# A change to a kernel

A Trainium2 kernel in Tile for eight cores. Each change is traced through the code before it is run; then its result is given, and at the end why.

## The inputs

From the reference program:

~~~python
D_MODEL = 2048
BATCH = 1
SEQ = 512
DEPTH = 1
GRID_W = 64
MIX_WIDTH = D_MODEL
MLA_HEADS = 8
MLA_NOPE = 128
MLA_ROPE = 64
MLA_V = 128
MLA_Q_RANK = 512
MLA_KV_RANK = 256
ROPE_THETA = 10000.0
NA_HEADS = 8
NA_HEAD_DIM = 128
NA_ROWS_MAX = 8
NA_COLS = 16
D_FF = 4 * D_MODEL
Q_BLOCK = 128
NORM_EPS = 1e-6
MLA_WIDTH = MLA_HEADS * MLA_V
NA_WIDTH = NA_HEADS * NA_HEAD_DIM
MLA_QK = MLA_NOPE + MLA_ROPE
IN_COLS = MLA_Q_RANK + MLA_KV_RANK + MLA_ROPE + 3 * NA_WIDTH
kernel_name = "hybrid_mla_natten_sqrelu_block"
_drawn_inputs = setup_float32
def setup_float32(seed: int = 0) -> dict:
    key = jax.random.key(0)
    ks = jax.random.split(key, 20)
    f32 = jnp.float32
    def nrm(k, shape, scale):
        return jax.random.normal(k, shape, f32) * scale
    def gain(k, n):
        return 1.0 + 0.02 * jax.random.normal(k, (DEPTH, n), f32)
    return {
        "x": jax.random.normal(ks[0], (BATCH, SEQ, D_MODEL), f32),
        "attn_norm_g": gain(ks[1], D_MODEL),
        "w_in": nrm(ks[2], (DEPTH, D_MODEL, IN_COLS), D_MODEL ** -0.5),
        "q_norm_g": gain(ks[3], MLA_Q_RANK),
        "w_uq": nrm(ks[4], (DEPTH, MLA_Q_RANK, MLA_HEADS * MLA_QK), MLA_Q_RANK ** -0.5),
        "kv_norm_g": gain(ks[5], MLA_KV_RANK),
        "w_ukv": nrm(ks[6], (DEPTH, MLA_KV_RANK, MLA_HEADS * (MLA_NOPE + MLA_V)), MLA_KV_RANK ** -0.5),
        "na_rpb": nrm(ks[7], (DEPTH, NA_HEADS, 2 * NA_ROWS_MAX - 1, 2 * NA_COLS - 1), 0.5),
        "mla_out_norm_g": gain(ks[8], MLA_WIDTH),
        "na_out_norm_g": gain(ks[9], NA_WIDTH),
        "w_out": nrm(ks[10], (DEPTH, MIX_WIDTH, D_MODEL), MIX_WIDTH ** -0.5),
        "mlp_norm_g": gain(ks[11], D_MODEL),
        "w_ff1": nrm(ks[12], (DEPTH, D_MODEL, D_FF), D_MODEL ** -0.5),
        "w_ff2": nrm(ks[13], (DEPTH, D_FF, D_MODEL), (1.5 * D_FF) ** -0.5),
        "final_norm_g": 1.0 + 0.02 * jax.random.normal(ks[14], (D_MODEL,), f32),
    }
def setup_float32(seed=0):
    import zlib
    import numpy as np
    out = dict(_drawn_inputs(seed))
    spreads = {}
    factors = {'q_norm_g': 5.861,
     'kv_norm_g': 3.314,
     'mla_out_norm_g': 5.713,
     'na_out_norm_g': 5.424,
     'mlp_norm_g': 4.31,
     'final_norm_g': 2.8}
    for name, (base, spread) in spreads.items():
        noise = np.random.default_rng([zlib.crc32(name.encode()), seed]).standard_normal(out[name].shape)
        drawn = base * np.exp(spread * noise) if base else spread * noise
        out[name] = __import__('jax').numpy.asarray(drawn.astype(out[name].dtype))
    for name, factor in factors.items():
        out[name] = (out[name] * factor).astype(out[name].dtype)
    return out
def setup_inputs():
    return {k: jnp.asarray(v).astype(jnp.bfloat16) for k, v in setup_float32(0).items()}
~~~

## The kernel

This version passes the check below. Parts that the changes do not touch are left out, as marked.

~~~python
import numpy as np
import ml_dtypes
import concourse.bass as bass
from concourse import mybir
BF = mybir.dt.bfloat16
F32 = mybir.dt.float32
ACT = mybir.ActivationFunctionType
ALU = mybir.AluOpType
AX = mybir.AxisListType
ALL = ("core_a", "core_b", "hbm")
EPS = 1e-6
NEG = -1e30
# ... lines 13 to 24 left out
def _constants():
    bf = ml_dtypes.bfloat16
    p = np.arange(128)
    ident = np.eye(128)
    flip = ((p[:, None] // 64 == p[None, :] // 64) & (p[:, None] % 64 + p[None, :] % 64 == 63)) * 1.0
    half = 32
    inv = 10000.0 ** (-np.arange(half, dtype=np.float64) / half)
    ang = inv[:, None] * np.arange(512)[None, :]
    cos64 = np.concatenate([np.cos(ang)] * 2, 0)
    sin64 = np.concatenate([np.sin(ang)] * 2, 0)
    cs = np.concatenate([cos64, sin64], 0)
    cos2 = np.concatenate([cos64, cos64], 0)
    sin2 = np.concatenate([sin64, sin64], 0)
    dup = np.zeros((128, 128))
    rot = np.zeros((128, 128))
    for m in range(128):
        k = m % 64
        dup[k, m] = 1.0
        if k < 32:
            rot[32 + k, m] = -1.0
        else:
            rot[k - 32, m] = 1.0
    u = p % 64
    c = 63 - u
    start = np.clip(c - 8, 0, 48)
    cp = np.arange(64)
    inw = (cp[None, :] >= start[:, None]) & (cp[None, :] < start[:, None] + 16)
    m01 = inw * 1.0
    mneg = np.where(inw, 0.0, NEG)
    sel = np.zeros((128, 64))
    for q in range(128):
# ... lines 56 to 70 stand in the diff
    out = outs[0]
    ident_np, pack_np = _constants()
# ... lines 73 to 81 stand in the diff
    from contextlib import ExitStack
    def after(dma, other):
        tc.add_manual_dep(
            dma.ins, other.ins.name, mybir.DependencyInfo(mybir.DependencyClass.Sync, mybir.DependencyReason.DATA), reason="turn"
        )
    with ExitStack() as es:
        per = es.enter_context(tc.sbuf_pool(name="per", bufs=1))
        work = es.enter_context(tc.sbuf_pool(name="work", bufs=2))
        psA = es.enter_context(tc.psum_pool(name="psA", bufs=1))
        psS = es.enter_context(tc.psum_pool(name="psS", bufs=3))
        psT = es.enter_context(tc.psum_pool(name="psT", bufs=1))
        es.enter_context(tc.manual_schedule())
        arena = es.enter_context(tc.sbuf_pool(name="arena", bufs=1))
        def at(kb, shape, dt, name):
            return arena.tile(shape, dt, name=name, tag=name, offset=kb * 1024)
# ... lines 97 to 101 left out
        def turn():
            turns[0] ^= 1
            return tpp[:, turns[0], :]
        ident = per.tile([128, 128], BF, name="ident")
        pack = per.tile([128, NPK], BF, name="pack")
        off = 0
        pk = {}
        for n, wd in PACK:
            pk[n] = pack[:, off : off + wd]
            off += wd
        warm = at(40, [128, 512], BF, "warm")
        nc.vector.memset(warm[:], 0.0)
        ones = per.tile([128, 128], BF, name="ones")
        nc.vector.memset(ones[:], 1.0)
        eps = per.tile([128, 1], F32, name="eps")
# ... lines 117 to 128 stand in the diff
        x2r = [per.tile([128, 8, 64], BF, name=f"x2r{h}") for h in range(2)]
        xss_all = per.tile([128, 8, 4], F32, name="xss_all")
# ... lines 131 to 137 stand in the diff
        T2 = per.tile([128, 14, 64], BF, name="T2")
        T2r = per.tile([128, 468], BF, name="T2r")
# ... lines 140 to 146 stand in the diff
            nc.scalar.activation(dst, src, ACT.Ln, bias=eps[:] if bias is None else bias, scale=1.0 / n)
# ... lines 148 to 164 stand in the diff
        nc.gpsimd.memset(rp[:], 0.0)
        nc.gpsimd.dma_start(out=rp[:, 48 : 48 + 465], in_=ins["na_rpb"][0, 0].rearrange("a b -> (a b)").rearrange("(o f) -> o f", o=1))
        nc.gpsimd.dma_start(out=rpb_d[:, :], in_=rp[:])
        def load_in(dst, col, lo, hi):
            return nc.sync.dma_start(
# ... lines 170 to 212 stand in the diff
                inc = cc.remote_dma_broadcast_einops(dst[:], src, remote_sem=sem, repeat=pat)
            else:
                inc = cc.remote_dma_broadcast_einops(dst[:], src, remote_sem=sem, rearrange=rearrange)
# ... lines 216 to 230 stand in the diff
            if gate is not None:
                after(d, gate)
            if len(seq) >= depth:
# ... lines 234 to 240 stand in the diff
        for r2_ in range(2):
            base = rpb_d[:, :]
            src = bass.AP(tensor=base.tensor, offset=(1 - r2_) * 31, ap=[[1, 64], [1, 468]])
# ... lines 244 to 257 stand in the diff
        qT = per.tile([128, 512], BF, name="qT")
        kT = per.tile([128, 512], BF, name="kT")
        nv = per.tile([128, 4, 128], BF, name="nv")
        qacc = psA.tile([128, 512], F32, name="qacc", tag="A1")
# ... lines 262 to 365 stand in the diff
            nc.vector.tensor_reduce(nm[:], sps[:], AX.X, ALU.max, negate=True)
            P = work.tile([128, 512], BF, name="P", bufs=3)
            sm = work.tile([128, 1], F32, name="sm", bufs=4)
            if scale is None:
                nc.scalar.activation(P[:], sps[:], ACT.Exp, bias=nm[:], accum_out=sm[:])
            else:
                nc.vector.tensor_tensor(nm[:], nm[:], scale, ALU.mult)
                nc.scalar.activation(P[:], sps[:], ACT.Exp, bias=nm[:], scale=scale, accum_out=sm[:])
            Pt[key] = (P, sm)
        def S_m(i):
            sps = psS.tile([128, 512], F32, name="sps", tag="S")
            nc.tensor.matmul(sps[:], qn[:, i * 128 : (i + 1) * 128], kn[:], start=True, stop=False)
            nc.tensor.matmul(sps[:], qr[:, i * 128 : (i + 1) * 128], krope[:], start=False, stop=True)
            softmax(sps, ("m", i), scale=rq[:, 0, i : i + 1])
        def S_n(i):
            sps = psS.tile([128, 512], F32, name="sps", tag="S")
            nc.tensor.matmul(sps[:], pk["flip"], T2[:, 6 - 2 * i : 14 - 2 * i, :].rearrange("p a b -> p (a b)"), start=True, stop=False)
            nc.tensor.matmul(sps[:], qT[:, i * 128 : (i + 1) * 128], kT[:], start=False, stop=True)
            softmax(sps, ("n", i))
        def B(kind, i):
            P, sm = Pt[kind, i]
            rs = work.tile([128, 1], F32, name="rs")
            nc.vector.reciprocal(rs[:], sm[:])
            nc.vector.tensor_scalar(P[:], P[:], rs[:], None, ALU.mult)
        def Tr(kind, i):
            P, sm = Pt.pop((kind, i))
            PT = PTm if kind == "m" else PTn
            tp = turn()
            for k in range(4):
                nc.tensor.transpose(tp[:, k * 128 : (k + 1) * 128], P[:, k * 128 : (k + 1) * 128], ident[:])
            nc.scalar.copy(PT[:, :, i * 128 : (i + 1) * 128], tp.rearrange("p (k q) -> p k q", k=4))
        sqs = {}
        def PV(kind, h, tag):
            v, PT, g, dst = (mv, PTm, gT[:, 24:25], a_all[h]) if kind == "m" else (nv, PTn, gT[:, 25:26], n_all[h])
            ops = psA.tile([128, 256], F32, name=f"{kind}ps", tag=tag)
            for k in range(4):
                nc.tensor.matmul(ops[:], v[:, k, :], PT[:, k, h * 256 : h * 256 + 256], start=k == 0, stop=k == 3)
            oT = per.tile([128, 256], BF, name=f"{kind}T{h}")
            nc.vector.tensor_scalar(oT[:], ops[:], g, None, ALU.mult)
            sq = per.tile([128, 256], BF, name=f"{kind}sq{h}")
            nc.scalar.activation(sq[:], ops[:], ACT.Square)
            sqs[kind, h] = sq
            return bcast(dst, oT[:])
        def Row(kind, h):
            dst = (ass_all if kind == "m" else nss_all)[h]
            sps = psS.tile([128, 256], F32, name="sps", tag="S")
            nc.tensor.matmul(sps[0:1, :], ones[:, 0:1], sqs[kind, h][:], start=True, stop=True)
            row = per.tile([1, 256], BF, name=f"{kind}row{h}")
            nc.vector.tensor_copy(row[:], sps[0:1, :])
            bcast(dst, row[:], "R p f -> S (R p) f")
        def vproj(lo, hi):
            for k in range(lo, hi):
                for t in range(4):
                    nc.tensor.matmul(vacc[:, t * 128 : (t + 1) * 128], xT[:, k, t * 128 : (t + 1) * 128], wqkv[2][:, k, :], start=(k == 0 and t == 0), stop=(k == 15 and t == 3), skip_group_check=True)
        def row_rms(rows, name):
            bps = psS.tile([128, 256], F32, name="sps", tag="S")
            nc.tensor.matmul(bps[:], ones[0:8, :], rows[:], start=True, stop=True)
            r = per.tile([128, 256], F32, name=name)
            inv_rms(r[:], bps[:], 1024)
            return r
        def wide(r):
            return r[:].unsqueeze(1).broadcast_to([128, 2, 256])
        def out_a(h, tag):
            psa = psA.tile([128, 2, 256], F32, name="psa", tag=tag)
            for m in range(2):
                for k in range(8):
                    nc.tensor.matmul(psa[:, m, :], wo[:, k, m * 128 : (m + 1) * 128], a_all[h][:, k, :], start=k == 0, stop=k == 7)
            return psa
        def base_x(h, psa, rab):
            t1 = work.tile([128, 2, 256], F32, name="t1")
            nc.vector.tensor_tensor(t1[:], psa[:], wide(rab), ALU.mult)
            b_ = at(40 + 2 * h, [128, 2, 256], F32, f"bx{h}")
            nc.vector.tensor_tensor(b_[:], t1[:], xTo[:, :, h * 256 : (h + 1) * 256], ALU.add)
            g_ = at(44 + 2 * h, [128, 2, 256], F32, f"gx{h}")
            for m in range(2):
                nc.scalar.activation(g_[:, m, :], b_[:, m, :], ACT.Copy, scale=gT[:, 26 + m : 27 + m])
            return b_, g_
        def norm_n(h):
            rnb = row_rms(nss_all[h], f"rnb{h}")
            rng = at(36 + 2 * h, [128, 2, 256], F32, f"rng{h}")
            for m in range(2):
                nc.vector.tensor_scalar(rng[:, m, :], rnb[:], gT[:, 26 + m : 27 + m], None, ALU.mult)
            return rnb, rng
        def out_n(h, tags, rng):
# ... lines 450 to 452 left out
            for m in range(2):
                ps = psA.tile([128, 256], F32, name="psn", tag=tags[m])
                for k in range(8):
                    nc.tensor.matmul(ps[:], wo[:, 8 + k, m * 128 : (m + 1) * 128], n_all[h][:, k, :], start=k == 0, stop=k == 7)
                t2 = work.tile([128, 256], F32, name="t2")
                nc.vector.tensor_tensor(t2[:], ps[:], rng[:, m, :], ALU.mult)
                nc.vector.tensor_tensor(x2g[:, m, :], t2[:], gx[h][:, m, :], ALU.add)
                sent.append(bcast(x2T[h][m], x2g[:, m, :]))
                psn.append(ps)
            return psn, sent[1]
        x2qs = []
        x2bs = []
        def own_x2(h, psn, rnb):
            t1 = work.tile([128, 2, 256], F32, name="t1")
            for m in range(2):
                nc.vector.tensor_tensor(t1[:, m, :], psn[m][:], rnb[:], ALU.mult)
            x2b = per.tile([128, 8, 2, 2, 16], BF, name=f"x2b{h}")
            x2q = per.tile([128, 2, 256], BF, name=f"x2q{h}")
            r4 = lambda ap: ap.rearrange("p (t s j) -> p t s j", t=2, s=8)
            for m in range(2):
                ov = x2b[:, :, m, :, :].rearrange("p s t j -> p t s j")
                nc.vector.tensor_tensor(ov, r4(t1[:, m, :]), r4(bx[h][:, m, :]), ALU.add)
                nc.scalar.activation(r4(x2q[:, m, :]), ov, ACT.Square)
# ... lines 476 to 511 stand in the diff
        Tr("n", 0)
        vproj(11, 13)
        B("n", 1)
        S_n(3)
# ... lines 516 to 523 stand in the diff
        PV("n", 0, "A0")
        Tr("n", 3)
        psa0 = out_a(0, "A1")
        Row("n", 0)
        PV("n", 1, "A3")
        rab1 = row_rms(ass_all[1], "rab1")
        psa1 = out_a(1, "A2")
        load_w1(1)
        bx[0], gx[0] = base_x(0, psa0, rab0)
        Row("n", 1)
        rnb0, rng0 = norm_n(0)
        psn0, x2_sent0 = out_n(0, ("A0", "A3"), rng0)
        bx[1], gx[1] = base_x(1, psa1, rab1)
        rnb1, rng1 = norm_n(1)
        psn1, x2_sent1 = out_n(1, ("A1", "A2"), rng1)
# ... lines 539 to 542 left out
        for h in range(2):
            bcast(x2r[h], x2bs[h][:].rearrange("p s m t j -> p s (m t j)"), rearrange="R p S f -> S p R f")
        w2 = at(0, [128, 8, 2048], BF, "w2")
        w23 = ins["w_ff2"][0].rearrange("(k p) e -> p k e", p=128)
# ... lines 547 to 549 left out
        hT = at(32, [128, 8, 512], BF, "hT")
        recv = [at(48 + 4 * t, [128, 2048], BF, f"recv{t}") for t in range(4)]
        fin = [at(64 + 4 * t, [128, 8, 256], BF, f"fin{t}") for t in range(4)]
        ff = 2
        def bank(shape):
            nonlocal ff
            ff += 1
            return psA.tile(shape, F32, name="ffp", tag=f"A{ff % 4}")
        for h in range(2):
            for g in range(2):
                if g == 0 and h == 0:
                    pss = [psS.tile([128, 256], F32, name="ffs", tag="S") for _ in range(3)]
                    pss += [psA.tile([128, 256], F32, name="ffp", tag="A0")]
                else:
                    pss = [bank([128, 256]) for _ in range(4)]
                order = [(q, m) for m in range(2) for q in range(4)] if h == 0 and g == 0 else [(q, m) for q in range(4) for m in range(2)]
                for q, m in order:
# ... lines 567 to 573 stand in the diff
                        nc.vector.tensor_tensor(hT[:, mt, h * 256 : (h + 1) * 256], rl[:], rl[:], ALU.mult)
                if h == 0 and g == 0:
                    xsp = psS.tile([128, 4], F32, name="xsp", tag="S")
                    for t in range(4):
                        for m in range(2):
                            nc.tensor.matmul(xsp[:, t : t + 1], x2qs[t // 2][:, m, (t % 2) * 128 : (t % 2) * 128 + 128], ones[:, 0:1], start=m == 0, stop=m == 1)
                    xss = per.tile([128, 4], F32, name="xss")
                    nc.vector.tensor_copy(xss[:], xsp[:])
                    bcast(xss_all, xss[:])
                    c1.__exit__(None, None, None)
        r2 = per.tile([128, 4], F32, name="r2")
        nc.vector.tensor_reduce(r2[:], xss_all[:].rearrange("p r t -> p t r"), AX.X, ALU.add)
        nc.vector.tensor_scalar(r2[:], r2[:], 1.0 / 2048, EPS, ALU.mult, ALU.add)
        nc.vector.reciprocal(r2[:], r2[:])
        x2o = []
        for h in range(2):
            o_ = per.tile([128, 8, 4, 32], BF, name=f"x2o{h}")
            nc.gpsimd.memset(o_[:], 0.0)
            for par in range(2):
                nc.gpsimd.tensor_copy(
                    o_[:, par::2, :, par * 16 : par * 16 + 16],
                    x2r[h][:, par::2, :].rearrange("p r (q j) -> p r q j", j=16),
                )
            x2o.append(o_)
        c2 = tc.collective(replica_groups=G, shared_outs=[r[:] for r in recv] + [f[:] for f in fin], sems=13)
        cc = c2.__enter__()
        s2 = cc.sems
        zt_ = {}
        def residual(t):
            z = psS.tile([128, 256], F32, name="z", tag="S")
            for c in range(4):
                for kk in range(4):
                    nc.tensor.matmul(
                        z[32 * c : 32 * c + 32, (kk % 2) * 128 : (kk % 2) * 128 + 128],
                        x2o[t // 2][:, 2 * c + kk // 2, 2 * (kk % 2) + t % 2, :], ident[:], start=kk == 0, stop=False, skip_group_check=True,
                    )
            zt_[t] = z
        def arrive(t, lo, hi):
            z = zt_[t]
            for half in range(2):
                for c in range(lo, hi):
                    nc.tensor.matmul(
                        z[32 * c : 32 * c + 32, :], pk["sel"][:, 32 * half : 32 * half + 32],
                        recv[t][:, c * 512 + half * 256 : c * 512 + half * 256 + 256], start=False, stop=half == 1, skip_group_check=True,
                    )
        grpf = per.tile([128, 128], F32, name="grpf")
        nc.gpsimd.tensor_copy(grpf[:], pk["grp"])
        def squares(t):
            junk = work.tile([128, 256], BF, name="zjunk")
            zs = work.tile([128, 1], F32, name="zs")
            nc.scalar.activation(junk[:], zt_[t][:], ACT.Square, accum_out=zs[:])
            return zs
        def finish(t, zs):
            zt = psS.tile([128, 1], F32, name="zt", tag="S")
            nc.tensor.matmul(zt[:, 0:1], grpf[:], zs[:], start=True, stop=True)
            rf = work.tile([128, 1], F32, name="rf")
            inv_rms(rf[:], zt[:, 0:1], 2048)
            o = work.tile([128, 256], BF, name="o")
            nc.vector.scalar_tensor_tensor(o[:], zt_[t][:], rf[:], g_fin[:], ALU.mult, ALU.mult)
            return o
        def gather(t, o):
            parts = 1 if t < 3 else 2
            n = 128 // parts
            for i in range(parts):
                dst = fin[t][:, 8 // parts * i : 8 // parts * (i + 1), :]
                sem = s2[8 + t + i]
                inc = cc.remote_dma_broadcast_einops(dst, o[n * i : n * i + n, :], remote_sem=sem, repeat="R (c p) f -> S (R p) c f", sizes={"c": 8 // parts})
                cc.wait_inc(sem, inc, acquire=[dst])
                w = 2048 // parts
                eng = nc.scalar if i else nc.sync
                eng.dma_start(out=out[0, t * 128 : t * 128 + 128, i * w : i * w + w], in_=dst.rearrange("p c f -> p (c f)"))
        for t in range(4):
            y = work.tile([128, 2048], BF, name="y")
            pieces = (2, 4) if t < 3 else (3, 4)
            lo = 0
            for c in range(4):
                if t == 3 and c == 3:
                    for half in range(2):
                        lo_, hi_ = c * 512 + half * 256, c * 512 + half * 256 + 256
                        ps = bank([128, 256])
                        for k in range(8):
                            nc.tensor.matmul(ps[:], hT[:, k, t * 128 : (t + 1) * 128], w2[:, k, lo_:hi_], start=k == 0, stop=k == 7)
                        nc.vector.tensor_scalar(y[:, lo_:hi_], ps[:], r2[:, t : t + 1], None, ALU.mult)
                    sl = slice(c * 512, (c + 1) * 512)
                    sem = s2[2 * t + 1]
                    inc = cc.remote_dma_broadcast_einops(recv[t][:, sl], y[:, sl], remote_sem=sem, rearrange="R (S p) f -> S (R p) f")
                    cc.wait_inc(sem, inc, acquire=[recv[t][:, sl]])
                    continue
                ps = bank([128, 512])
                for k in range(8):
                    nc.tensor.matmul(ps[:], hT[:, k, t * 128 : (t + 1) * 128], w2[:, k, c * 512 : (c + 1) * 512], start=k == 0, stop=k == 7)
                sl = slice(c * 512, (c + 1) * 512)
                if c % 2 == 0:
                    nc.scalar.activation(y[:, sl], ps[:], ACT.Copy, scale=r2[:, t : t + 1])
                else:
                    nc.vector.tensor_scalar(y[:, sl], ps[:], r2[:, t : t + 1], None, ALU.mult)
                if c + 1 in pieces:
                    sl = slice(lo * 512, (c + 1) * 512)
                    sem = s2[2 * t + pieces.index(c + 1)]
                    inc = cc.remote_dma_broadcast_einops(recv[t][:, sl], y[:, sl], remote_sem=sem, rearrange="R (S p) f -> S (R p) f")
                    cc.wait_inc(sem, inc, acquire=[recv[t][:, sl]])
                    lo = c + 1
# ... lines 676 to 685 left out
~~~

## The check

Each version is built for the chip and then run in the instruction-level simulator with its race detector on. The run must end, and the outputs must be finite and agree with the reference within bounds. A version can fail by a data race, a semaphore race, a deadlock, NaN or inf, wrong values, a read of memory that it has not written, or a refusal by the build. The simulator fills memory that was never written with NaN and refuses most reads of bytes that still belong to an earlier tile. Tile gives a tile its slot at its first write; tiles of one tag take their slots in the order in which the code first writes them, while other ready work may be reordered; a deadlock over slots is found when the kernel is built. The race detector takes semaphore waits and drains, with what follows from them, as order. Queue order serves between TensorE's matmuls and transposes, except in the row-tile case below; on another engine it does not order a compute instruction's write after an earlier compute instruction's read, whatever the distance. It also counts as data races, when nothing orders them, two engines on one PSUM bank and 32-partition quadrant, reads included; two matmuls from different row tiles of one tiling mode into one bank and quadrant; and two Pool instructions in which different Q7 cores both read or both write the same 16 partitions, the cores being counted from each operand's start partition. A wait on an engine's compute instruction covers its earlier compute instructions. Most reads of SBUF or PSUM bytes last written under another tensor's name are refused, padding included.

## Change 1, to the kernel above

~~~diff
--- before.py
+++ after.py
@@ -56,15 +56,16 @@
         sel[q, q % 16] = 1.0
         sel[q, 48 + q % 16] = 1.0
     grp = (p[:, None] % 16 == p[None, :] % 16) * 1.0
-    s2 = np.stack([p < 4, (p >= 4) & (p < 6)], 1) * 1.0
-    skv = np.repeat(s2[:, 1:2], 128, 1)
+    h2, g4 = p // 4, p % 4
+    s2 = np.stack([(h2 == hh) & sel_ for hh in range(2) for sel_ in (g4 < 2, g4 == 2)], 1) * 1.0
+    skv = np.concatenate([np.repeat(s2[:, 1:2], 128, 1), np.repeat(s2[:, 3:4], 128, 1)], 1)
     bfpack = np.concatenate([dup, rot, s2, skv, cos2, sin2, cs, flip, m01, mneg, sel, grp], 1).astype(bf)
     return ident.astype(bf), bfpack
-PACK = (("dup", 128), ("rot", 128), ("s2", 2), ("skv", 128), ("cos2", 512), ("sin2", 512), ("cs", 512),
+PACK = (("dup", 128), ("rot", 128), ("s2", 4), ("skv", 256), ("cos2", 512), ("sin2", 512), ("cs", 512),
         ("flip", 128), ("m01", 64), ("mneg", 64), ("sel", 64), ("grp", 128))
-PACK0 = 386
-PACKC = 1410
-PACK1 = 1922
+PACK0 = 516
+PACKC = 1540
+PACK1 = 2052
 def kernel(tc, ins, outs):
     nc = tc.nc
     G = [list(range(8))]
@@ -73,9 +74,9 @@
     ident_d = nc.inline_tensor(ident_np, name="ident_c")
     pack_d = nc.inline_tensor(pack_np, name="pack_c")
     NPK = pack_np.shape[1]
-    pid = nc.sync.partition_id()
+    pid = nc.sync.snap(nc.sync.partition_id())
     pid_v = nc.vector.partition_id()
-    pid_g = nc.gpsimd.partition_id()
+    pid_a = nc.scalar.partition_id()
     rpb_d = nc.dram_tensor("rpb_pad", [1, 576], BF)
     x3 = ins["x"][0].rearrange("(t p) d -> p t d", p=128)
     w_in = ins["w_in"][0]
@@ -117,12 +118,13 @@
         nc.vector.memset(eps[:], EPS)
         zero = per.tile([128, 1], F32, name="zero")
         nc.vector.memset(zero[:], 0.0)
-        w1 = per.tile([128, 16, 1024], BF, name="w1")
+        w1 = []
         wo = at(72, [128, 16, 256], BF, "wo")
         lat_all = at(48, [128, 8, 512], BF, "lat_all")
         n_all = [at(56 + 4 * h, [128, 8, 256], BF, f"n_all{h}") for h in range(2)]
         a_all = [at(64 + 4 * h, [128, 8, 256], BF, f"a_all{h}") for h in range(2)]
-        lss_all = per.tile([8, 512], BF, name="lss_all")
+        lss_all = per.tile([8, 256], BF, name="lss_all")
+        ms_all = per.tile([128, 8, 2], F32, name="ms_all")
         nss_all = [per.tile([8, 256], BF, name=f"nss_all{h}") for h in range(2)]
         ass_all = [per.tile([8, 256], BF, name=f"ass_all{h}") for h in range(2)]
         x2T = [[per.tile([128, 8, 256], BF, name=f"x2T{h}{m}") for m in range(2)] for h in range(2)]
@@ -131,7 +133,7 @@
         graw = per.tile([16, 128], BF, name="graw")
         graw2 = per.tile([32, 128], BF, name="graw2")
         gT = per.tile([128, 32], F32, name="gT")
-        gcol = per.tile([128, 1], F32, name="gcol")
+        gcol = per.tile([128, 2], F32, name="gcol")
         g_fin = per.tile([128, 256], BF, name="g_fin")
         wuq = per.tile([128, 4, 256], BF, name="wuq")
         wukv = per.tile([128, 2, 256], BF, name="wukv")
@@ -140,7 +142,7 @@
         rp = per.tile([1, 576], BF, name="rp")
         xTo = per.tile([128, 2, 512], F32, name="xTo")
         xown = per.tile([128, 4, 256], BF, name="xown")
-        ss = per.tile([128, 4, 4], F32, name="ss")
+        ss = per.tile([128, 2, 5], F32, name="ss")
         rx = per.tile([128, 4], F32, name="rx")
         rb = per.tile([128, 512], F32, name="rb")
         def inv_rms(dst, src, n, bias=None):
@@ -148,17 +150,24 @@
             nc.scalar.activation(dst, dst, ACT.Exp, scale=-0.5)
         xn = at(0, [128, 4, 2048], BF, "xn")
         xT = at(16, [128, 16, 512], BF, "xT")
-        wl = at(32, [128, 16, 128], BF, "wl")
+        wl = at(72, [128, 16, 256], BF, "wl")
         wqkv = [at(36 + 4 * j, [128, 16, 128], BF, f"wn{j}") for j in range(3)]
         nc.gpsimd.memset(graw2[:], 1.0)
-        nc.sync.dma_start(out=ident[:], in_=ident_d[:, :])
+        chunks = ((0, 2), (2, 6), (6, 10), (10, 14), (14, 16))
+        x_in = ins["x"][0]
+        nc.scalar.dma_start(out=ident[:], in_=ident_d[:, :])
         nc.scalar.dma_start(out=graw[:], in_=ins["attn_norm_g"][0].rearrange("(k p) -> k p", p=128))
+        for lo, hi in chunks:
+            nc.scalar.dma_start(
+                out=wl[:, lo:hi, :],
+                in_=w_in[lo * 128 : hi * 128, bass.ds(pid_a % 4 * 256, 256)].rearrange("(k p) e -> p k e", p=128),
+            )
         for name, lo, hi in (("q_norm_g", 16, 20), ("kv_norm_g", 20, 22), ("mla_out_norm_g", 24, 25), ("na_out_norm_g", 25, 26), ("mlp_norm_g", 26, 28)):
             nc.gpsimd.dma_start(out=graw2[lo:hi, :], in_=ins[name][0].rearrange("(k p) -> k p", p=128))
         c1 = tc.collective(
             replica_groups=G,
-            shared_outs=[t[:] for t in (lat_all, lss_all, *n_all, *a_all, *nss_all, *ass_all, *x2T[0], *x2T[1], *x2r, xss_all)],
-            sems=17,
+            shared_outs=[t[:] for t in (lat_all, lss_all, ms_all, *n_all, *a_all, *nss_all, *ass_all, *x2T[0], *x2T[1], *x2r, xss_all)],
+            sems=18,
         )
         cc = c1.__enter__()
         slots = iter(cc.sems)
@@ -170,43 +179,58 @@
                 out=dst[:, lo:hi, :],
                 in_=w_in[lo * 128 : hi * 128, bass.ds(pid * 128 + col, 128)].rearrange("(k p) e -> p k e", p=128),
             )
-        for lo, hi in ((0, 4), (4, 8), (8, 12), (12, 16)):
-            nc.sync.dma_start(out=xn[:, :, lo * 128 : hi * 128], in_=x3[:, :, lo * 128 : hi * 128])
-            if hi % 4 == 0:
-                load_in(wl, 0, hi - 4, hi)
+        def load_x(other, lo, hi):
+            row = pid // 4 * 256
+            if other:
+                row = 256 - row
+            return nc.sync.dma_start(
+                out=xn[:, 2 * other : 2 * other + 2, lo * 128 : hi * 128],
+                in_=x_in[bass.ds(row, 256), lo * 128 : hi * 128].rearrange("(t p) d -> p t d", p=128),
+            )
+        for lo, hi in chunks:
+            load_x(0, lo, hi)
         uq3 = ins["w_uq"][0].rearrange("(k p) e -> p k e", p=128)
         nc.sync.dma_start(out=wuq[:, :, 0:192], in_=uq3)
         nc.sync.dma_start(out=wukv[:], in_=ins["w_ukv"][0].rearrange("(k p) e -> p k e", p=128))
         nc.sync.dma_start(out=pack[:, 0:PACK0], in_=pack_d[:, 0:PACK0])
-        load_in(wqkv[0], 832, 0, 8)
-        nc.sync.dma_start(out=pack[:, PACK0:PACKC], in_=pack_d[:, PACK0:PACKC])
-        load_in(wqkv[0], 832, 8, 16)
         wps = psS.tile([128, 512], F32, name="wps", tag="S")
         for i in range(9):
             nc.tensor.matmul(wps[:], warm[:, 0:128], warm[:], start=True, stop=True)
         gps = turn()[:, 0:16]
         nc.tensor.transpose(gps, graw[:], ident[0:16, 0:16])
         nc.vector.tensor_copy(gT[:, 0:16], gps)
-        zacc = psA.tile([128, 512], F32, name="zacc", tag="A0")
+        zacc = [psA.tile([128, 256], F32, name=f"zacc{m}", tag=f"A{3 * m}") for m in range(2)]
         def latent(k):
-            nc.tensor.matmul(zacc[:], wl[:, k, :], xT[:, k, :], start=k == 0, stop=k == 15)
-        def square_x(c, t):
-            junk = work.tile([128, 512], BF, name="junk")
-            nc.scalar.activation(junk[:], xn[:, t, c * 512 : (c + 1) * 512], ACT.Square, accum_out=ss[:, t, c : c + 1])
+            for m in range(2):
+                nc.tensor.matmul(zacc[m][:], wl[:, k, m * 128 : (m + 1) * 128], xT[:, k, 0:256], start=k == 0, stop=k == 15)
+        def square_x(c):
+            lo, hi = chunks[c]
+            for t in range(2):
+                junk = work.tile([128, 512], BF, name="junk")
+                nc.scalar.activation(junk[:, 0 : (hi - lo) * 128], xn[:, t, lo * 128 : hi * 128], ACT.Square, accum_out=ss[:, t, c : c + 1])
+        def flip_x(k, other, on_act=False):
+            tp = psS.tile([128, 256], BF, name="xtp", tag="S")
+            for t in range(2):
+                nc.tensor.transpose(tp[:, t * 128 : (t + 1) * 128], xn[:, 2 * other + t, k * 128 : (k + 1) * 128], ident[:])
+            dst = xT[:, k, 256 * other : 256 * other + 256]
+            if on_act:
+                nc.scalar.activation(dst, tp[:], ACT.Copy, scale=gT[:, k : k + 1])
+            else:
+                nc.vector.tensor_scalar(dst, tp[:], gT[:, k : k + 1], None, ALU.mult)
         for k in range(16):
-            square_x(k // 4, k % 4)
-            tp = psS.tile([128, 512], BF, name="xtp", tag="S")
-            for t in range(4):
-                nc.tensor.transpose(tp[:, t * 128 : (t + 1) * 128], xn[:, t, k * 128 : (k + 1) * 128], ident[:])
-            nc.vector.tensor_scalar(xT[:, k, :], tp[:], gT[:, k : k + 1], None, ALU.mult)
+            for c, (lo, hi) in enumerate(chunks):
+                if lo == k:
+                    square_x(c)
+            flip_x(k, 0)
             if k >= 2:
                 latent(k - 2)
+            if k == 9:
+                gps2 = turn()[:, 0:32]
+                nc.tensor.transpose(gps2, graw2[:], ident[0:32, 0:32])
+                nc.vector.tensor_copy(gT[:, 16:32], gps2[:, 16:32])
+                nc.vector.tensor_copy(gcol[:], gT[:, bass.ds(pid_v % 4 * 2 + 16, 2)])
         latent(14)
-        gps2 = turn()[:, 0:32]
-        nc.tensor.transpose(gps2, graw2[:], ident[0:32, 0:32])
         latent(15)
-        nc.vector.tensor_copy(gT[:, 16:32], gps2[:, 16:32])
-        nc.vector.tensor_copy(gcol[:], gT[:, bass.ds(pid_v + 16, 1)])
         def bcast(dst, src, pat="R p f -> S p R f", rearrange=None):
             sem = next(slots)
             if rearrange is None:
@@ -216,15 +240,16 @@
             trig = cc.last_trigger
             cc.wait_inc(sem, inc, acquire=[dst[:]])
             return trig
-        zl = per.tile([128, 512], BF, name="zl")
-        ms = per.tile([128, 4], F32, name="ms")
-        nc.vector.tensor_reduce(ms[:], ss[:], AX.X, ALU.add)
-        zl_done = nc.vector.tensor_scalar(zl[:], zacc[:], gcol[:], None, ALU.mult)
-        lat_sent = bcast(lat_all, zl[:])
-        nc.gpsimd.tensor_copy(xown[:], xn[:, :, bass.ds(pid_g * 256, 256)])
-        inv_rms(rx[:], ms[:], 2048)
-        zsq = per.tile([128, 512], BF, name="zsq")
-        nc.scalar.activation(zsq[:], zacc[:], ACT.Square)
+        zl = per.tile([128, 2, 256], BF, name="zl")
+        mso = per.tile([128, 2], F32, name="mso")
+        nc.vector.tensor_reduce(mso[:], ss[:], AX.X, ALU.add)
+        bcast(ms_all, mso[:])
+        nc.scalar.activation(zl[:, 1, :], zacc[1][:], ACT.Copy, scale=gcol[:, 1:2])
+        zl_done = nc.vector.tensor_scalar(zl[:, 0, :], zacc[0][:], gcol[:, 0:1], None, ALU.mult)
+        lat_sent = bcast(lat_all, zl[:].rearrange("p m f -> p (m f)"))
+        zsq = per.tile([128, 2, 256], BF, name="zsq")
+        for m in range(2):
+            nc.scalar.activation(zsq[:, m, :], zacc[m][:], ACT.Square)
         seq = []
         def load(out_, in_, gate=None, depth=2):
             d = nc.sync.dma_start(out=out_, in_=in_)
@@ -234,7 +259,13 @@
                 after(d, seq[-depth])
             seq.append(d)
             return d
-        after(nc.sync.dma_start(out=pack[:, PACKC:PACK1], in_=pack_d[:, PACKC:PACK1]), zl_done)
+        for i in range(2):
+            d = load_x(1, 8 * i, 8 * i + 8)
+            if i == 0:
+                after(d, zl_done)
+        nc.sync.dma_start(out=pack[:, PACK0:PACK1], in_=pack_d[:, PACK0:PACK1])
+        for i in range(2):
+            load_in(wqkv[0], 832, 8 * i, 8 * i + 8)
         for i in range(2):
             load_in(wqkv[1], 832 + 1024, 8 * i, 8 * i + 8)
         nc.sync.dma_start(out=pack[:, PACK1:NPK], in_=pack_d[:, PACK1:NPK])
@@ -244,14 +275,16 @@
             nc.sync.dma_start(out=T2r[r2_ * 64 : (r2_ + 1) * 64], in_=src)
         for i in range(2):
             load_in(wqkv[2], 832 + 2048, 8 * i, 8 * i + 8)
+        nc.sync.dma_start(out=xown[:], in_=x3[:, :, bass.ds(pid * 256, 256)])
         wo3 = ins["w_out"][0].rearrange("(k p) e -> p k e", p=128)
         for i in range(2):
             load(wo[:, 8 * i : 8 * i + 8, :], wo3[:, 8 * i : 8 * i + 8, :])
         load(g_fin[:], bass.AP(tensor=ins["final_norm_g"], offset=0, ap=[[256, 8], [0, 16], [1, 256]]))
         def load_w1(b, gate=None):
+            w1.append(at(80 + 8 * b, [128, 16, 256], BF, f"w1_{b}"))
             for i in range(2):
                 load(
-                    w1[:, 8 * i : 8 * i + 8, b * 256 : (b + 1) * 256],
+                    w1[b][:, 8 * i : 8 * i + 8, :],
                     ins["w_ff1"][0, i * 1024 : (i + 1) * 1024, b * 256 : (b + 1) * 256].rearrange("(k p) e -> p k e", p=128),
                     gate,
                 )
@@ -262,104 +295,109 @@
         def proj(acc, j, lo, hi):
             for k in range(lo, hi):
                 nc.tensor.matmul(acc[:], wqkv[j][:, k, :], xT[:, k, :], start=k == 0, stop=k == 15)
+        zrp = psS.tile([128, 256], F32, name="zrp", tag="S")
+        for m in range(2):
+            nc.tensor.matmul(zrp[0:1, :], ones[:, 0:1], zsq[:, m, :], start=m == 0, stop=m == 1)
+        zrow = per.tile([1, 256], BF, name="zrow")
+        nc.vector.tensor_copy(zrow[:], zrp[0:1, :])
+        bcast(lss_all, zrow[:], "R p f -> S (R p) f")
+        wps2 = psS.tile([128, 512], F32, name="wps", tag="S")
+        for i in range(6):
+            nc.tensor.matmul(wps2[:], warm[:, 0:128], warm[:], start=True, stop=True)
+        nc.vector.tensor_scalar(wuq[:, :, 192:224], wuq[:, :, 160:192], -1.0, None, ALU.mult)
+        nc.vector.tensor_copy(wuq[:, :, 224:256], wuq[:, :, 128:160])
+        ms = per.tile([128, 4], F32, name="ms")
+        nc.vector.tensor_copy(ms[:].rearrange("p (h t) -> p h t", h=2), ms_all[:, 0::4, :])
+        inv_rms(rx[:], ms[:], 2048)
         exq = per.tile([128, 4], F32, name="exq")
         nc.vector.tensor_scalar(exq[:], ms[:], EPS / 2048, EPS * EPS, ALU.mult, ALU.add)
+        des = []
+        for t in range(4):
+            de = work.tile([128, 128], BF, name="de", bufs=4)
+            nc.vector.tensor_scalar(de[:], ident[:], exq[:, t : t + 1], 256.0, ALU.mult, ALU.mult)
+            des.append(de)
         his = []
-        for t in range(2):
+        for t in range(4):
             hi = work.tile([128, 128], BF, name="dhi", bufs=4)
             lo = work.tile([128, 128], BF, name="dlo", bufs=4)
             nc.vector.tensor_scalar(hi[:], ident[:], rx[:, t : t + 1], None, ALU.mult)
             nc.vector.scalar_tensor_tensor(lo[:], ident[:], rx[:, t : t + 1], hi[:], ALU.mult, ALU.subtract)
             his.append((hi, lo))
-        proj(qacc, 0, 0, 5)
-        zrp = psS.tile([128, 512], F32, name="zrp", tag="S")
-        nc.tensor.matmul(zrp[0:1, :], ones[:, 0:1], zsq[:], start=True, stop=True)
-        zrow = per.tile([1, 512], BF, name="zrow")
-        nc.vector.tensor_copy(zrow[:], zrp[0:1, :])
-        bcast(lss_all, zrow[:], "R p f -> S (R p) f")
-        for t in range(2, 4):
-            hi = work.tile([128, 128], BF, name="dhi", bufs=4)
-            lo = work.tile([128, 128], BF, name="dlo", bufs=4)
-            nc.vector.tensor_scalar(hi[:], ident[:], rx[:, t : t + 1], None, ALU.mult)
-            nc.vector.scalar_tensor_tensor(lo[:], ident[:], rx[:, t : t + 1], hi[:], ALU.mult, ALU.subtract)
-            his.append((hi, lo))
-        proj(qacc, 0, 5, 8)
-        rps = psS.tile([128, 512], F32, name="rps", tag="S")
-        for t, (hi, lo) in enumerate(his):
-            sl = rps[:, t * 128 : (t + 1) * 128]
-            nc.tensor.matmul(sl, ones[:], hi[:], start=t == 0, stop=False, skip_group_check=True)
-            nc.tensor.matmul(sl, ones[:], lo[:], start=False, stop=t == 3, skip_group_check=True)
-        nc.scalar.copy(rb[:], rps[:])
-        des = []
-        for t in range(4):
-            de = work.tile([128, 128], BF, name="de", bufs=4)
-            nc.vector.tensor_scalar(de[:], ident[:], exq[:, t : t + 1], 256.0, ALU.mult, ALU.mult)
-            des.append(de)
-        proj(qacc, 0, 8, 10)
-        for m in range(2):
-            tp = turn()
-            for t in range(4):
-                nc.tensor.transpose(tp[:, t * 128 : (t + 1) * 128], xown[:, t, m * 128 : (m + 1) * 128], ident[:])
-            nc.scalar.copy(xTo[:, m, :], tp)
         kvb = psA.tile([128, 512], F32, name="kvb", tag="A0")
         for t in range(4):
             nc.tensor.matmul(kvb[:, t * 128 : (t + 1) * 128], ones[:], des[t][:], start=t == 0, stop=False, skip_group_check=True)
-        proj(qacc, 0, 10, 12)
-        nc.vector.tensor_scalar(wuq[:, :, 192:224], wuq[:, :, 160:192], -1.0, None, ALU.mult)
-        nc.vector.tensor_copy(wuq[:, :, 224:256], wuq[:, :, 128:160])
-        cosr = at(13, [128, 512], BF, "cosr")
-        sinr = at(14, [128, 512], BF, "sinr")
-        nc.gpsimd.tensor_tensor(cosr[:], pk["cos2"], rb[:], ALU.mult)
-        nc.gpsimd.tensor_tensor(sinr[:], pk["sin2"], rb[:], ALU.mult)
+        def lat(j):
+            return lat_all[:, j // 2 :: 4, (j % 2) * 256 : (j % 2) * 256 + 256]
+        def row_rx():
+            rps = psS.tile([128, 512], F32, name="rps", tag="S")
+            for t, (hi, lo) in enumerate(his):
+                sl = rps[:, t * 128 : (t + 1) * 128]
+                nc.tensor.matmul(sl, ones[:], hi[:], start=t == 0, stop=False, skip_group_check=True)
+                nc.tensor.matmul(sl, ones[:], lo[:], start=False, stop=t == 3, skip_group_check=True)
+            nc.scalar.copy(rb[:], rps[:])
+        def own_x():
+            for m in range(2):
+                tp = turn()
+                for t in range(4):
+                    nc.tensor.transpose(tp[:, t * 128 : (t + 1) * 128], xown[:, t, m * 128 : (m + 1) * 128], ident[:])
+                nc.scalar.copy(xTo[:, m, :], tp)
         win = T2r[:]
         win = bass.AP(tensor=win.tensor, offset=win.offset, ap=[win.ap[0], [31, 14], [1, 64]])
         nc.gpsimd.tensor_tensor(T2[:], win, pk["mneg"].unsqueeze(1).broadcast_to([128, 14, 64]), ALU.add)
-        qn = at(8, [128, 512], BF, "qn")
-        qr = at(9, [128, 512], BF, "qr")
-        kn = at(10, [128, 512], BF, "kn")
-        mv = at(11, [128, 4, 128], BF, "mv")
-        krope = at(12, [128, 512], BF, "krope")
-        k1 = at(32, [128, 512], F32, "k1")
-        k2 = at(34, [128, 512], F32, "k2")
+        qn = at(104, [128, 512], BF, "qn")
+        qr = at(105, [128, 512], BF, "qr")
+        kn = at(106, [128, 512], BF, "kn")
+        mv = at(107, [128, 4, 128], BF, "mv")
+        krope = at(108, [128, 512], BF, "krope")
+        k1 = at(72, [128, 512], F32, "k1")
+        k2 = at(74, [128, 512], F32, "k2")
         kx = psS.tile([128, 512], F32, name="kx", tag="S")
-        nc.tensor.matmul(kx[:], pk["dup"][0:64, :], lat_all[0:64, 6, :], start=True, stop=True)
+        nc.tensor.matmul(kx[:], pk["dup"][0:64, :], lat(6)[0:64], start=True, stop=True)
         kr = psS.tile([128, 512], F32, name="kr", tag="S")
-        nc.tensor.matmul(kr[:], pk["rot"][0:64, :], lat_all[0:64, 6, :], start=True, stop=True)
-        nc.vector.tensor_tensor(k1[:], kx[:], cosr[:], ALU.mult)
-        nc.vector.tensor_tensor(k2[:], kr[:], sinr[:], ALU.mult)
-        nc.vector.tensor_tensor(krope[:], k1[:], k2[:], ALU.add)
-        nc.tensor.matmul(kvb[:], pk["skv"][0:8, :], lss_all[:], start=False, stop=True, skip_group_check=True)
-        rkvb = at(0, [128, 512], F32, "rkvb")
-        inv_rms(rkvb[:], kvb[:], 256, bias=zero[:])
+        nc.tensor.matmul(kr[:], pk["rot"][0:64, :], lat(6)[0:64], start=True, stop=True)
         qps = psA.tile([128, 512], F32, name="qps", tag="A2")
         for k in range(4):
-            nc.tensor.matmul(qps[:], wuq[:, k, 0:128], lat_all[:, k, :], start=k == 0, stop=k == 3)
+            nc.tensor.matmul(qps[:], wuq[:, k, 0:128], lat(k), start=k == 0, stop=k == 3)
         nc.scalar.copy(qn[:], qps[:])
+        row_rx()
+        for hh in range(2):
+            nc.tensor.matmul(kvb[:, hh * 256 : hh * 256 + 256], pk["skv"][0:8, hh * 128 : hh * 128 + 128], lss_all[:], start=False, stop=hh == 1, skip_group_check=True)
+        rkvb = at(110, [128, 512], F32, "rkvb")
+        inv_rms(rkvb[:], kvb[:], 256, bias=zero[:])
         kps = psA.tile([128, 512], F32, name="kps", tag="A3")
         for k in range(2):
-            nc.tensor.matmul(kps[:], wukv[:, k, 0:128], lat_all[:, 4 + k, :], start=k == 0, stop=k == 1)
+            nc.tensor.matmul(kps[:], wukv[:, k, 0:128], lat(4 + k), start=k == 0, stop=k == 1)
+        q2ps = psS.tile([128, 512], F32, name="q2ps", tag="S")
+        for k in range(4):
+            nc.tensor.matmul(q2ps[:], wuq[:, k, 128:256], lat(k), start=k == 0, stop=k == 3)
+        nc.vector.tensor_tensor(k1[:], kx[:], pk["cos2"], ALU.mult)
+        nc.vector.tensor_tensor(k2[:], kr[:], pk["sin2"], ALU.mult)
+        nc.vector.tensor_tensor(k1[:], k1[:], k2[:], ALU.add)
+        nc.vector.tensor_tensor(qr[:], q2ps[:], pk["cs"], ALU.mult)
         nc.vector.tensor_tensor(kn[:], kps[:], rkvb[:], ALU.mult)
+        nc.vector.tensor_tensor(krope[:], k1[:], rb[:], ALU.mult)
         stp = psS.tile([128, 8], F32, name="stp", tag="S")
         for t in range(4):
-            nc.tensor.matmul(stp[:, 2 * t : 2 * t + 2], lss_all[:, t * 128 : (t + 1) * 128], pk["s2"][0:8, :], start=True, stop=True)
+            nc.tensor.matmul(stp[:, 2 * t : 2 * t + 2], lss_all[:, (t % 2) * 128 : (t % 2) * 128 + 128], pk["s2"][0:8, (t // 2) * 2 : (t // 2) * 2 + 2], start=True, stop=True)
         rq = per.tile([128, 2, 4], F32, name="rq")
         st3 = stp[:].rearrange("p (t j) -> p j t", j=2)
         nc.vector.scalar_tensor_tensor(rq[:, 0, :], st3[:, 0, :], 1.0 / 512, exq[:], ALU.mult, ALU.add)
         nc.vector.scalar_tensor_tensor(rq[:, 1, :], st3[:, 1, :], 1.0 / 256, exq[:], ALU.mult, ALU.add)
         inv_rms(rq[:], rq[:], 1, bias=zero[:])
-        q2ps = psS.tile([128, 512], F32, name="q2ps", tag="S")
-        for k in range(4):
-            nc.tensor.matmul(q2ps[:], wuq[:, k, 128:256], lat_all[:, k, :], start=k == 0, stop=k == 3)
-        nc.vector.tensor_tensor(qr[:], q2ps[:], pk["cs"], ALU.mult)
         nc.vector.tensor_scalar(rq[:, 0, :], rq[:, 0, :], 192 ** -0.5, None, ALU.mult)
         vps = psA.tile([128, 512], F32, name="vps", tag="A2")
         for t in range(4):
             for k in range(2):
-                nc.tensor.matmul(vps[:, t * 128 : (t + 1) * 128], lat_all[:, 4 + k, t * 128 : (t + 1) * 128], wukv[:, k, 128:256], start=k == 0, stop=k == 1)
+                nc.tensor.matmul(
+                    vps[:, t * 128 : (t + 1) * 128], lat_all[:, (t // 2) * 4 + 2, k * 256 + (t % 2) * 128 : k * 256 + (t % 2) * 128 + 128],
+                    wukv[:, k, 128:256], start=k == 0, stop=k == 1,
+                )
         for t in range(4):
             nc.scalar.activation(mv[:, t, :], vps[:, t * 128 : (t + 1) * 128], ACT.Copy, scale=rq[:, 1, t : t + 1])
-        PTm = at(0, [128, 4, 512], BF, "PTm")
-        PTn = at(4, [128, 4, 512], BF, "PTn")
+        for k in range(8):
+            flip_x(k, 1, k % 2 == 0)
+        PTm = at(96, [128, 4, 512], BF, "PTm")
+        PTn = at(100, [128, 4, 512], BF, "PTn")
         Pt = {}
         def softmax(sps, key, scale=None):
             nm = work.tile([128, 1], F32, name="nm", bufs=4)
@@ -476,36 +514,44 @@
             x2qs.append(x2q)
             x2bs.append(x2b)
         bx, gx = [None] * 2, [None] * 2
-        proj(qacc, 0, 12, 16)
+        hv = pid_v // 4 * 256
+        def unrotate(dst, acc, scale):
+            for o, pos in ((0, hv), (1, 256 - hv)):
+                sl = bass.ds(pos, 256)
+                nc.vector.scalar_tensor_tensor(dst[:, sl], acc[:, 256 * o : 256 * o + 256], scale, rb[:, sl], ALU.mult, ALU.mult)
         S_m(0)
         S_m(1)
         S_m(2)
-        kacc = psA.tile([128, 512], F32, name="kacc", tag="A0")
-        proj(kacc, 1, 0, 7)
+        for k in range(8, 16):
+            flip_x(k, 1, k % 2 == 0)
+        proj(qacc, 0, 0, 6)
         B("m", 0)
         Tr("m", 0)
-        nc.vector.scalar_tensor_tensor(qT[:], qacc[:], 128 ** -0.5, rb[:], ALU.mult, ALU.mult)
-        proj(kacc, 1, 7, 10)
+        proj(qacc, 0, 6, 10)
         B("m", 1)
         Tr("m", 1)
         B("m", 2)
         S_m(3)
-        proj(kacc, 1, 10, 12)
+        proj(qacc, 0, 10, 13)
         Tr("m", 2)
-        PV("m", 0, "A1")
-        proj(kacc, 1, 12, 16)
+        PV("m", 0, "A3")
+        kacc = psA.tile([128, 512], F32, name="kacc", tag="A0")
+        proj(qacc, 0, 13, 16)
         B("m", 3)
-        nc.vector.tensor_tensor(kT[:], kacc[:], rb[:], ALU.mult)
+        unrotate(qT, qacc, 128 ** -0.5)
         Tr("m", 3)
+        proj(kacc, 1, 0, 8)
+        PV("m", 1, "A1")
+        Row("m", 0)
+        proj(kacc, 1, 8, 16)
+        unrotate(kT, kacc, 1.0)
+        Row("m", 1)
         vacc = psA.tile([128, 512], F32, name="vacc", tag="A2")
         vproj(0, 5)
         S_n(0)
-        PV("m", 1, "A3")
         S_n(1)
-        Row("m", 0)
         vproj(5, 8)
         S_n(2)
-        Row("m", 1)
         load_w1(0)
         vproj(8, 11)
         B("n", 0)
@@ -516,8 +562,14 @@
         Tr("n", 1)
         vproj(13, 16)
         B("n", 2)
-        for t in range(4):
-            nc.scalar.activation(nv[:, t, :], vacc[:, t * 128 : (t + 1) * 128], ACT.Copy, scale=rx[:, t : t + 1])
+        tv = pid_v // 4 * 2
+        for o, pos in ((0, tv), (1, 2 - tv)):
+            sl = bass.ds(pos, 2)
+            nc.vector.tensor_tensor(
+                nv[:, sl, :], vacc[:, 256 * o : 256 * o + 256].rearrange("p (t e) -> p t e", t=2),
+                rx[:, sl].unsqueeze(2).broadcast_to([128, 2, 128]), ALU.mult,
+            )
+        own_x()
         Tr("n", 2)
         rab0 = row_rms(ass_all[0], "rab0")
         B("n", 3)
@@ -567,7 +619,7 @@
                     mt = 4 * g + q
                     ps = pss[q]
                     for k in range(8):
-                        nc.tensor.matmul(ps[:], w1[:, 2 * k + m, mt * 128 : (mt + 1) * 128], x2T[h][m][:, k, :], start=m == 0 and k == 0, stop=m == 1 and k == 7)
+                        nc.tensor.matmul(ps[:], w1[mt // 2][:, 2 * k + m, (mt % 2) * 128 : (mt % 2) * 128 + 128], x2T[h][m][:, k, :], start=m == 0 and k == 0, stop=m == 1 and k == 7)
                     if m == 1:
                         rl = work.tile([128, 256], F32, name="rl")
                         nc.scalar.activation(rl[:], ps[:], ACT.Relu)
~~~

### Trace

**Step 1. The hunks in order.**
- Constants: `s2` to 4 columns, `skv` to 256, `PACK0/PACKC/PACK1` become 516/1540/2052.
- `pid` snapped; `pid_a` on scalar replaces `pid_g`.
- `w1` becomes a list; `lss_all` is [8, 256]; `ms_all` is new; `gcol` has 2 columns; `ss` is [128, 2, 5].
- `wl` moves from arena 32 KiB to 72 KiB, [128, 16, 256]; five scalar loads; `sems=18`.
- `load_x`, two `zacc` tiles on A0 and A3, `flip_x` on tag S.
- `mso`, `zl`, `zsq` and their broadcasts.
- Sync loads reordered: other x half, packs, `wqkv`, `xown`, `wo`, `w1_b` at 80 + 8b.
- Projection hunk: `zrp`, `wps2` reading `warm`, `lat`, `row_rx`, `own_x`; `qn`…`krope` at 104–108, `k1`/`k2` at 72/74, `rkvb` at 110, `PTm`/`PTn` at 96/100.
- - Schedule hunk: `unrotate`, tags A1 and A3 reassigned; `nv` now written by the Vector engine; `w1[mt // 2]` in the feed-forward.

**Step 2. Pack widths.** 128 + 128 + 4 + 256 = 516; adding `cos2` and `sin2` gives 1540; adding `cs` gives 2052. These equal the three constants, and the first slice holds `dup`, `rot`, `s2` and `skv`.

**Step 3. Does the latent column split stay in range?** `pid_a % 4 * 256` is at most 768, so columns reach 1024, well inside `IN_COLS` = 512 + 256 + 64 + 3072. Core 3 or 7 carries 64 rope columns and extra columns; `lat(6)[0:64]` takes only the rope ones. `gcol` reads `gT` columns 16 to 23; 22 and 23 come from `graw2`, which `memset(graw2[:], 1.0)` fills. The gain is defined everywhere.

**Step 4. Do the statistics add up?** Chunk widths are 256, 512, 512, 512, 256, so `junk[:, 0:512]` suffices and `ss` columns 0 to 4 are all written for t = 0 and 1. `ms_all[:, 0::4, :]` takes cores 0 and 4, one for each row half, and yields a [128, 2, 2] matching `ms`. For `s2`, `h2 = p // 4` is 0 for cores 0–3 and 1 for 4–7; `g4 < 2` marks the q columns and `g4 == 2` the kv columns. Each half takes its own four cores.

**Step 5. Do 18 semaphores suffice?** Broadcasts printed: `ms_all`, `lat_all`, `lss_all` make 3; `PV` 4; `Row` 4; `x2T` 4; `x2r` 2; `xss_all` 1. The sum is 18, equal to `sems=18`.

**Step 6. Row-half order.** Core 5 has row base 256: `xT[:, k, 0:256]` holds rows 256–511. `unrotate` sends accumulator columns 0:256 to `hv` = 1 * 256 = 256 and columns 256:512 to 0. `tv` = 2 for `nv` agrees. Every slice stays within 512 columns or 4 tiles.

**Step 7. Who owns the bytes of `warm` when `wps2` reads them?** `warm = at(40, [128, 512], BF, "warm")` covers 40 to 41 KiB. `wqkv[1]` is at 36 + 4 = 40, covering 40 to 44. The code writes `load_in(wqkv[1], ...)` before `nc.tensor.matmul(wps2[:], warm[:, 0:128], warm[:], ...)`. Those DMA writes need bytes that `warm` cannot release until `wps2` has run. If the Sync queue alone is held, TensorE can still reach `wps2`: what precedes it is `latent` and `zrp`, needing `wl`, `xn` and `zsq`, none loaded after `wqkv[1]`. Then the load would proceed late. If instructions are placed strictly as written, this already closes a cycle. The printed lines do not show which rule `manual_schedule` uses, so this place alone stays open.

**Step 8. Who owns 72–76 KiB when `k1` and `k2` are written?** `wl` covers 16 * 256 * 2 = 8192 bytes, 72 to 80; its last read is `latent(15)`. `wo = at(72, [128, 16, 256], BF, "wo")` is the same 8192 bytes. Its first write is `load(wo[:, 8 * i : 8 * i + 8, :], ...)` on the Sync queue, in the text before the projection hunk. `k1` is 512 * 4 = 2048 bytes, 72 to 74; `k2` is 74 to 76. Both lie inside `wo`. In the old code they lay at 32 and 34, inside the dead `wl`.

Could `k1` come first? `wo` has a different tag, so the tag rule does not fix the order, but `wo` is first in the text and its bytes come free at `latent(15)`. Before it, the Sync queue waits for `zl_done`, for the `rpb_d` write that feeds `T2r`, and at most for `wps2`. `k1` needs `kx`, which reads `lat_all` after a broadcast from eight cores, and stands on the Vector queue behind the twelve `de`/`hi`/`lo` operations. `wo` takes the slot.

**Step 9. Follow `k1` with `wo` holding the slot.** `wo` is released only after its last reader, the second `out_n`. On TensorE that stands behind `S_m(0)`, which reads `krope`, itself made from `k1[:]` times `rb[:]`. So `k1` waits for `wo` to be released, the release for `out_n`, and `out_n` for `krope`, hence `k1`. The ring closes. Tag S shows it even sooner: three slots hold `kx`, `kr`, `rps`; `q2ps` needs the slot of `kx`, read by `k1`.

Might the slot be overwritten instead, giving a refused read of `wo`? Tile awaits an earlier tile's release before a first write, so the ring is found at the build and no such read is reached.

**Step 10. Remaining places.** `qn`…`rkvb` occupy 104 to 112 and `PTm`/`PTn` 96 to 104. `w1_2` (96–104) and `w1_3` (104–112) share these bytes; their `load_w1` calls are in omitted lines. Only calls 0 and 1 are printed, at 80–96, disjoint. PSUM A0 passes from `zacc[0]` to `kvb` to `kacc`, A3 from `zacc[1]` to `kps` to `PV("m", 0)`, each with its readers earlier. `unrotate` has one PSUM tensor input plus `rb` in SBUF, within the rule of the Trainium skill's page "PSUM — Partial Sum Buffer" that allows at most one tensor input from PSUM. These close.

**Step 11. Weighing.** The arithmetic and the semaphore count hold. Two arena overlaps do not: `warm` under `wqkv[1]`, which a held Sync queue might survive, and `k1`/`k2` under a live `wo`, which makes a cycle once `wo` is granted first. The forecast is a slot deadlock at the build; a refused read is the lesser alternative should overlapping writes merely be ordered by address.

Verdict before the run: it deadlocks (chance of passing: 9 in 100).

### Result

The version deadlocked.

~~~text
concourse.bass_interp.DeadlockException: Deadlock detected!
Tile k1_421 (needed by I-456, InstTensorTensor from kernel.py::373) is waiting for a slot of tag 'k1' (without tag= or offset=, a tile's tag is its name) of pool 'arena' (bufs=1); live tiles on the bytes of that tag's free slots: wo_132.
Tile stp_462 (needed by I-463, InstMatmult from kernel.py::381) is waiting for a slot of tag 'S' of pool 'psS' (bufs=3); all of that tag's slots are held by kr_425, kx_423, q2ps_451.
If the tiles on a line above must be live at the same time, raise bufs= for their tag or give some of them another tag.
If tiles on the same bytes must be live at the same time, give one of them other bytes, for example with offset= or a larger ring window.
Core 0, ins I-457, InstTensorTensor from kernel.py::374 deadlocked waiting for instruction I-456, InstTensorTensor from kernel.py::373 to start in instruction I-457
Core 0, ins I-458, InstTensorTensor from kernel.py::375 deadlocked waiting for instruction I-457, InstTensorTensor from kernel.py::374 to complete in instruction I-458
Core 0, ins I-458, InstTensorTensor from kernel.py::375 deadlocked waiting for instruction I-456, InstTensorTensor from kernel.py::373 to complete in instruction I-458
Core 0, ins I-459, InstTensorTensor from kernel.py::376 deadlocked waiting for instruction I-458, InstTensorTensor from kernel.py::375 to start in instruction I-459
Core 0, ins I-460, InstTensorTensor from kernel.py::377 deadlocked waiting for instruction I-459, InstTensorTensor from kernel.py::376 to start in instruction I-460
Core 0, ins I-461, InstTensorTensor from kernel.py::378 deadlocked waiting for instruction I-458, InstTensorTensor from kernel.py::375 to complete in instruction I-461
Core 0, ins I-461, InstTensorTensor from kernel.py::378 deadlocked waiting for instruction I-460, InstTensorTensor from kernel.py::377 to start in instruction I-461
[cut]
~~~

## Trying a fix

Step 9 of the trace found this fault: `k1_421`, needed by I-456, waits at 72 KiB for live `wo_132`, while `stp_462` waits behind `kx_423`, `kr_425` and `q2ps_451`. The offsets 72 and 74 are the slip. Bytes 32 to 36, vacated by `wl`, hold both scratch tiles before `hT`.

~~~diff
--- before.py
+++ after.py
@@ -350,6 +350,6 @@
         mv = at(107, [128, 4, 128], BF, "mv")
         krope = at(108, [128, 512], BF, "krope")
-        k1 = at(72, [128, 512], F32, "k1")
-        k2 = at(74, [128, 512], F32, "k2")
+        k1 = at(32, [128, 512], F32, "k1")
+        k2 = at(34, [128, 512], F32, "k2")
         kx = psS.tile([128, 512], F32, name="kx", tag="S")
         nc.tensor.matmul(kx[:], pk["dup"][0:64, :], lat(6)[0:64], start=True, stop=True)
~~~

`k1` and `k2` take 2 KiB each, 32 to 36, between `xT` and `wqkv[0]`; the next printed tenant is `hT`, long after `krope`. Then `kx` and `kr` are read and `stp` gets a slot. `warm` under `wqkv[1]` closes, since TensorE passed `wps2` and `wo` was already live. The space total does not grow. Left-out `load_w1` calls over `PTm` and `qn`, and a race or wrong value hidden by the deadlock, remain the risks; a pass is likelier. Chance of passing: 79 in 100.

The patched version passed the check.

The pass confirms that moving `k1` and `k2` off the bytes of `wo` cures the fault, and that the left-out `load_w1` calls hid no second one; the patched version was not run on a chip. No order is added and the rest of the change stands. The printed lines show no overlap given up. Tiles of their own in the pool `per` would need 4 KiB more per partition, for which no room is left.

## Why change 1 failed

The deciding rule is the builder's, as the message shows: a tile takes its bytes at its first write and must await a live tile there, so two tiles on the same bytes cannot both be live. In the kernel before the change, `k1` and `k2` lay over the old `wl`, dead after `latent(15)`, and no printed tile live at that point shared the bytes of `wo`.

On a chip. The build stops while the instructions are being ordered, so no program exists and nothing reaches a chip.

The trace in hindsight. Steps 8 and 9 decided it, with the right pair and the right ring. Step 8 argues from timing that `wo` comes first; Tile keeps the first writes of overlapping tiles placed by offset in program order, so `wo` precedes `k1` whatever the queues do.

Step 9 is false in one detail: "three slots hold `kx`, `kr`, `rps`; `q2ps` needs the slot of `kx`". The message shows `kr_425`, `kx_423` and `q2ps_451` holding them and `stp_462` waiting; `nc.scalar.copy(rb[:], rps[:])` needs no `k1`, so `rps` had freed its slot.

Step 7 left the overlap of `warm` and `wqkv[1]` open, and its remark on strict placement did not apply. `wps2` needs nothing loaded after `wqkv[1]`, so the load only waits for it; the patched version keeps those lines. Step 11 is therefore false where it counts that overlap among the two that do not hold.

Step 10 left the omitted `load_w1` calls unread; the patched version, with the same `PTm`, `PTn` and `w1_b` offsets, settles that.

To carry over. When a change moves arena tiles to new offsets, list for each byte range the tiles in order of first write and check that the earlier tile's last reader does not depend on the later tile. A load issued early for late use holds its bytes the whole way.
